# A change to a kernel

A Trainium2 kernel in raw Bass. Each change is traced through the code before it is run; then its result is given, and at the end why.

## The inputs

From the reference program:

~~~python
D_MODEL = 2048
BATCH = 1
SEQ = 512
DEPTH = 1
CHUNK = 64
N_PREV_CHUNKS = 8
BAND = (N_PREV_CHUNKS + 1) * CHUNK
ATTN_HEADS = 8
ATTN_HEAD_DIM = 128
ATTN_WIDTH = ATTN_HEADS * ATTN_HEAD_DIM
REL_CLIP = 128
SSM_WIDTH = D_MODEL // 2
SSM_GROUP = 16
SSM_GROUPS = SSM_WIDTH // SSM_GROUP
SSM_STATE = 64
DT_MIN = 0.001
DT_MAX = 0.1
IN_SPLITS = (ATTN_WIDTH, 2 * ATTN_WIDTH, 3 * ATTN_WIDTH, 3 * ATTN_WIDTH + SSM_WIDTH,
             3 * ATTN_WIDTH + SSM_WIDTH + D_MODEL)
IN_WIDTH = 3 * ATTN_WIDTH + SSM_WIDTH + 2 * D_MODEL
PEER_HEADS = 8
PEER_NKEYS = 128
PEER_EXPERTS = PEER_NKEYS * PEER_NKEYS
PEER_HALF = 128
PEER_QDIM = 2 * PEER_HALF
PEER_TOPK = 16
PEER_BLOCK = 128
PLE_DIM = 256
LN_EPS = 1e-5
kernel_name = "hybrid_chunk_attn_s5_peer_deepnorm"
~~~

The reference program's inputs, by name, type and shape:

~~~text
x: float32 [1, 512, 2048]
p: float32 [1, 1, 512, 256]
ln_in_g: float32 [2048]
ln_in_b: float32 [2048]
w_in: float32 [1, 2048, 8192]
attn_rel_bias: float32 [1, 8, 257]
ssm_lam_re: float32 [1, 64, 64]
ssm_lam_im: float32 [1, 64, 64]
ssm_log_dt: float32 [1, 64]
ssm_b_re: float32 [1, 64, 64, 16]
ssm_b_im: float32 [1, 64, 64, 16]
ssm_c_re: float32 [1, 64, 16, 64]
ssm_c_im: float32 [1, 64, 16, 64]
ssm_d: float32 [1, 64, 16]
w_ssm_glu: float32 [1, 1024, 1024]
w_attn_up: float32 [1, 1024, 2048]
w_ssm_up: float32 [1, 1024, 2048]
w_mix_out: float32 [1, 2048, 2048]
ln1_g: float32 [1, 2048]
ln1_b: float32 [1, 2048]
w_peer_q: float32 [1, 2048, 2048]
peer_sub_keys: float32 [1, 8, 2, 128, 128]
peer_u: float32 [1, 16384, 2048]
peer_v: float32 [1, 16384, 2048]
ple_w_in: float32 [1, 256, 2048]
ple_norm_g: float32 [1, 2048]
ple_w_gate: float32 [1, 2048, 2048]
ln2_g: float32 [1, 2048]
ln2_b: float32 [1, 2048]
~~~

## The kernel

This version passes the check below. Parts that the changes do not touch are left out, as marked.

~~~python
import concourse.bass as bass
import numpy as np
from concourse import mybir
F32 = mybir.dt.float32
F32R = mybir.dt.float32r
U32 = mybir.dt.uint32
ALU = mybir.AluOpType
ACT = mybir.ActivationFunctionType
AX = mybir.AxisListType
P = 128
S = 512
D = 2048
TT = S // P
DC = D // P
HEADS, DH = 8, 128
W2 = 1024
WC = W2 // P
GROUPS, GCH, ST = 64, 16, 64
LC = 8
NC = S // LC
CB_G = 8
CB_Q = CB_G // 2
QN = GROUPS // 2
RH, NK, TOPK = 8, 128, 16
# ... lines 25 to 32 stand in the diff
PAIRS = SB // 2
LAST_ORDER = ((0, 0), (0, 1), (1, 0), (1, 1), (0, 2), (1, 2))
# ... lines 35 to 43 left out
SL = 2048
HALF = SL // 2
N_IN = 64
N_GLU = 4
N_UP = 16
N_OUT, N_Q, N_GATE = 16, 16, 16
N_U, N_V = 128, 128
AT_GLU = N_IN
AT_UP = AT_GLU + N_GLU
AT_OUT = AT_UP + N_UP
AT_Q = AT_OUT + N_OUT
AT_GATE = AT_Q + N_Q
AT_U = AT_GATE + N_GATE
AT_V = AT_U + N_U
N_SLABS = AT_V + N_V
BLK_GLU = N_IN + 1
BLK_UP = BLK_GLU + 2 * N_GLU
BLK_OUT = BLK_UP + 2 * N_UP
# ... lines 62 to 68 stand in the diff
ROUND = 1.5 * 2.0**23
PI_F32 = 3.1415925
# ... lines 71 to 82 left out
        last = eng.scalar_tensor_tensor(o_im, ta, -1.0, tb, ALU.mult, ALU.subtract)
    else:
        last = eng.tensor_tensor(o_im, ta, tb, ALU.add)
    eng.drain()
    return last
def build_trunk(nc, x, p_t, vecs, weights, band_ext, lam_re, lam_im, log_dt, b_in, c_in, d_skip,
                keys_t, ple_w, out):
    kb = 1024
    base = 1152
    ring_at, a_at = base, base + 48 * kb
    c_at = a_at + 64 * kb
    k_at = c_at + 32 * kb
    w_at = k_at + 2 * kb
    def sb(name, shape, at, dt=F32):
        return nc.alloc_sbuf_tensor_at(name, shape, dt, offset=int(at))
    def w(name, shape, at_kb, dt=F32):
        return sb(name, shape, w_at + at_kb * kb, dt)
    raw = [sb(f"raw{i}", [P, SL], ring_at + 8 * kb * i) for i in range(2)]
    whi = [sb(f"whi{i}", [P, SL], ring_at + 16 * kb + 8 * kb * i, F32R) for i in range(2)]
# ... lines 102 to 162 left out
    res = sb("res", [P, TT, D], a_at)
# ... lines 164 to 170 left out
    h1_hi = w("h1_hi", [P, DC, S], 0, F32R)
    h1_lo = w("h1_lo", [P, DC, S], 32, F32R)
# ... lines 173 to 178 left out
    mt = [w(f"mt{i}", [P, S], 70 + 2 * i) for i in range(2)]
# ... lines 180 to 210 left out
    act_in = [sb(f"act_in{k}", [P, 4, SD], a_at + (32 + 12 * k) * kb) for k in range(2)]
    gate_in = [sb(f"gate_in{k}", [P, 4, SD], a_at + (38 + 12 * k) * kb) for k in range(2)]
    ew_hi = [[sb(f"ew_hi0{k}", [P, 4, SD], c_at + 12 * k * kb, F32R) for k in range(2)],
             [w("ew_hi10", [P, 4, SD], 24, F32R), w("ew_hi11", [P, 4, SD], 54, F32R)]]
    ew_lo = [[sb(f"ew_lo0{k}", [P, 4, SD], c_at + (6 + 12 * k) * kb, F32R) for k in range(2)],
# ... lines 216 to 221 stand in the diff
    cell_f = w("cell_f", [P, PICKS], 67)
    cell_u = w("cell_u", [P, PICKS], 67.5, U32)
# ... lines 224 to 226 left out
    ln2_g = w("ln2_g", [P, D], 32)
    ln2_b = w("ln2_b", [P, D], 40)
    ps = [nc.alloc_psum_tensor(f"bank{i}", [P, S], F32) for i in range(8)]
    ps_p, ps_s, ps_t, ps_x, ps_y = ps[0:2], ps[2:4], ps[4:6], ps[6], ps[7]
    ps_pt = [ps_t[0], ps_t[1], ps_s[0], ps_s[1]]
# ... lines 232 to 237 stand in the diff
    act_d = dram("act_d", [SB, P, 4, SD])
    gates_d = dram("gates_d", [SB, 4, P, SD])
    act_last_d = dram("act_last_d", [EB, P, P])
    v_rows_d = dram("v_rows_d", [SB, 4, P, 4, 512])
    band_d = dram("band_d", [HEADS, P, 2 * P])
    y_d = dram("y_d", [P, CB_G, NC])
    sem = {}
    def sm(name):
        sem[name] = nc.alloc_semaphore(name)
        return sem[name]
    raw_landed = [sm("raw_landed0"), sm("raw_landed1")]
    hi_made, lo_made, blk_done, evac = sm("hi_made"), sm("lo_made"), sm("blk_done"), sm("evac")
# ... lines 250 to 258 left out
    turn_hi, turn_lo, h0_stored = sm("turn_hi"), sm("turn_lo"), sm("h0_stored")
# ... lines 260 to 263 left out
    k_zeroed, k_stored, toep_landed = sm("k_zeroed"), sm("k_stored"), sm("toep_landed")
# ... lines 265 to 269 left out
    g_stored = [sm("g_stored0"), sm("g_stored1")]
# ... lines 271 to 274 left out
    mt_turned, mt_used = sm("mt_turned"), sm("mt_used")
# ... lines 276 to 278 left out
    picks_made, exps_made, places_made = sm("picks_made"), sm("exps_made"), sm("places_made")
    zeros_made, zeros_laid = sm("zeros_made"), sm("zeros_laid")
    gate_placed = [sm(f"gate_placed{t}") for t in range(TD)]
    act_stored = [sm("act_stored0"), sm("act_stored1")]
# ... lines 283 to 285 left out
    branch_made = sm("branch_made")
    rows_laid, tables_made = sm("rows_laid"), sm("tables_made")
# ... lines 288 to 293 stand in the diff
    def wait_tile(engine, first, t):
        if t in POOL_TILES[first]:
            engine.wait_ge(pool_h_ready, pool_count(first) + POOL_TILES[first].index(t) + 1)
# ... lines 297 to 302 stand in the diff
            queue.dma_start(v_rows_d[bass.ds(sbn, 1), :, :, c, :].rearrange("a i p n -> p (a i) n"),
                            weights[bass.ds(AT_V + 4 * sbn + c, 1), :, :].rearrange("a p (i n) -> (a p) i n", i=4)
                            ).then_inc(rows_laid, 16)
        @block.sync
        def _(sp):
            def load_slab(n, slot):
                sp.wait_ge(lo_made, 2 * n + 1)
                sp.dma_start(raw[slot][:, :], weights[bass.ds(n, 1), :, :].rearrange("a p n -> (a p) n")
                             ).then_inc(raw_landed[slot], 16)
# ... lines 312 to 370 left out
            sp.wait_ge(merged, DC + 1)
# ... lines 372 to 388 left out
            with sp.Fori(AT_Q // 2 + 1, AT_GATE // 2 + 1) as j:
                for s in range(2):
                    load_slab(2 * j + s, s)
            sp.wait_ge(zeros_made, 1)
            with sp.Fori(0, N_GATE // 2) as j:
                for s in range(2):
                    load_slab(AT_GATE + 2 + 2 * j + s, s)
# ... lines 396 to 441 stand in the diff
                if second:
                    sp.wait_ge(ew_made, 8 * (J + 1) + 1)
# ... lines 444 to 452 left out
            for h in range(2):
                sp.wait_ge(act_stored[h], 32 * (EB // 2) + 16)
# ... lines 455 to 461 left out
            for nth, t in enumerate(LN2_ORDER):
                sp.wait_ge(h_ready, 2 * TT - pool_count(2) + nth + 1)
                sp.dma_start(out[t * P:(t + 1) * P, :], res[:, t, :]).then_inc(out_stored, 16)
# ... lines 465 to 467 left out
        def _(pool):
# ... lines 469 to 475 left out
                               pattern=[[-1, P]], channel_multiplier=1).then_inc(ident_made, 1)
            pool.sem_inc(lo_made, 3)
# ... lines 478 to 484 stand in the diff
                pool.drain()
                pool.tensor_tensor(out_, prm[:, 19, :], b, op1)
# ... lines 487 to 509 left out
            def low_part(j, slot):
                for half in range(2):
                    part = slice(half * HALF, (half + 1) * HALF)
                    pool.wait_ge(hi_made, 4 * j + 2 * slot + half + 1)
                    pool.tensor_tensor(wlo[slot][:, part], raw[slot][:, part],
                                       whi[slot][:, part].bitcast(F32), ALU.subtract).then_inc(lo_made, 1)
# ... lines 516 to 556 left out
            def low_parts(first, end):
                with pool.Fori(first, end) as j:
                    for slot in range(2):
                        low_part(j, slot)
            def biases(b, first):
                for n, t in enumerate(POOL_TILES[first]):
                    pool.wait_ge(gained, pool_count(first) + n + 1)
# ... lines 564 to 570 stand in the diff
            for k in range(PICKS):
                for t in range(TD):
# ... lines 573 to 580 left out
            def gather_acts(batch):
                for k in range(8 * batch, 8 * batch + 8):
                    pool.indirect_dma_start(out=act_p[:, k:k + 1], out_offset=None, in_=cells_d,
                                            in_offset=bass.IndirectOffsetOnAxis(ap=cell_u[:, k:k + 1], axis=0)
                                            ).then_inc(act_landed, 16)
            def gather_row(k):
                pool.indirect_dma_start(out=row[k % ROWS][:, :], out_offset=None, in_=experts_d,
                                        in_offset=bass.IndirectOffsetOnAxis(ap=expert_u[:, k:k + 1], axis=0)
# ... lines 589 to 594 stand in the diff
            gather_acts(0)
            for k in range(1, PICKS):
# ... lines 597 to 603 left out
        def _(act):
            copy = ACT.Copy
            def normalise(tiles, first, t, nth=None):
                act.wait_ge(rstd_ready, TT * first + (t if nth is None else nth) + 1)
                act.activation(tiles[:, t, :], tiles[:, t, :], ACT.Identity, bias=shift[:, t:t + 1],
                               scale=rstd[:, t:t + 1]).then_inc(xn_ready, 1)
            def std_of(first, t, nth=None):
                act.wait_ge(var_ready, TT * first + (t if nth is None else nth) + 1)
# ... lines 612 to 615 left out
            def turned_hi(dst, first):
                for t in range(TT):
                    for g in range(4):
                        act.wait_ge(turned, 16 * (first - 1) + 4 * t + g + 1)
                        act.activation(dst[:, 4 * g:4 * g + 4, t * P:(t + 1) * P],
                                       ps[4 * (t % 2) + g][:, :].rearrange("p (c t) -> p c t", c=4),
                                       copy).then_inc(turn_hi, 1)
# ... lines 623 to 628 left out
            def first_hi(slot, half):
                act.wait_ge(raw_landed[slot], 16)
                part = slice(half * HALF, (half + 1) * HALF)
# ... lines 632 to 653 left out
            def head(i, begins):
                def split_next(b):
                    nxt = b + 1
                    slot = nxt % 2
                    act.wait_ge(raw_landed[slot], 16 * (4 * i + nxt // 2 + 1))
                    act.wait_ge(blk_done, 8 * i + b + 1)
                    for half in range(2):
                        cols = slice(half * HALF, (half + 1) * HALF)
# ... lines 662 to 751 left out
            def next_hi(at, j, s, used_sem, used):
                slot = (s + 1) % 2
                act.wait_ge(raw_landed[slot], 16 * (at // 2 + j + 1 + s))
                act.wait_ge(used_sem, used)
                for half in range(2):
                    part = slice(half * HALF, (half + 1) * HALF)
# ... lines 758 to 786 left out
            for t in range(TT):
                act.dma_start(res[:, t, :], h0_d[t]).then_inc(res_landed, 16)
            def projections(at, blk0, o0, func, start=0, end=DC // 2, more=None):
                with act.Fori(start, end) as j:
                    for s in range(2):
                        o = 2 * j + s
                        next_hi(at, j, s, blk_done, blk0 + o)
                        act.wait_ge(blk_done, blk0 + o + 1)
                        act.wait_ge(mt_turned, o0 + o + 1)
                        act.activation(mt[s][:, :], ps_p[s][:, :], func).then_inc(evac, 1)
# ... lines 797 to 799 left out
            def embedding_out(q):
                t, c = q // 4, q % 4
                act.wait_ge(pw_done, q + 1)
                act.activation(emb[:, t, c * 512:(c + 1) * 512], ps[2 + q % 2][:, :], copy).then_inc(pw_evac, 1)
# ... lines 804 to 813 left out
            def squares(o):
                act.drain()
                act.activation(junk[:, :], emb[:, :, :].rearrange("p t d -> p (t d)")[:, bass.ds(o * 1024, 1024)],
                               ACT.Square, accum_out=sq_sum[:, bass.ds(o, 1)]).then_inc(sq_made, 1)
            projections(AT_Q, BLK_Q, N_OUT, copy, 0, DC // 4, squares)
            projections(AT_Q, BLK_Q, N_OUT, copy, DC // 4, DC // 2)
# ... lines 820 to 857 stand in the diff
                        act.activation(whi[slot][:, part], raw[slot][:, part], copy).then_inc(hi_made, 1)
                    if last:
                        continue
                    for b in ((0, 1) if m == 0 else (m + 1,) if m < 7 else ()):
                        act.wait_ge(ew_mul, 8 * J + b + 1)
                        act.activation(ew_hi[nxt][b // 4][:, b % 4, :], ew[:, b % 4, :], copy).then_inc(ew_hi_made, 1)
# ... lines 864 to 872 left out
        def _(pe):
            def block_of(bank, slot, n, rhs_hi, rhs_lo, chunk_ready=None, by_dve=None):
                if by_dve is not None:
                    pe.wait_ge(dve_lo_made, by_dve + 1)
                for half in range(2):
                    if by_dve is None:
                        pe.wait_ge(lo_made, 2 * n + half + 4)
                    for c in range(8 * half, 8 * half + 8):
                        cols = slice(c * P, (c + 1) * P)
                        if chunk_ready is not None:
                            chunk_ready(c)
                        pe.matmul(bank[:, :], whi[slot][:, cols], rhs_hi[:, c, :], start=c == 0, stop=False)
                        pe.matmul(bank[:, :], whi[slot][:, cols], rhs_lo[:, c, :], start=False, stop=False)
                        last = pe.matmul(bank[:, :], wlo[slot][:, cols], rhs_hi[:, c, :], start=False,
                                         stop=c == DC - 1)
                last.then_inc(blk_done, 1)
# ... lines 889 to 912 left out
            def first_block():
                for c in range(DC):
                    if c % 8 == 0:
                        pe.wait_ge(lo_made, c // 8 + 4)
                    cols = slice(c * P, (c + 1) * P)
# ... lines 918 to 1020 left out
            def two_blocks(n, slot, blk, rhs, pieces=False):
                for half in range(2):
# ... lines 1023 to 1026 left out
                    hi, lo = rhs[half]
                    for c in range(WC):
                        if pieces and c % 2 == 0:
                            pe.wait_ge(split_lo_made, c // 2 + 1)
                        part = slice(half * HALF + c * P, half * HALF + (c + 1) * P)
# ... lines 1032 to 1043 left out
            def projections(at, blk0, o0, rhs_hi, rhs_lo, second, chunk_ready=None):
# ... lines 1045 to 1047 left out
                def then(o, s):
                    pe.wait_ge(evac, blk0 + o - BLK_GLU + 3)
                    pe.wait_ge(mt_used, o0 + o + 1)
                    second(o, s).then_inc(mt_turned, 1)
# ... lines 1052 to 1072 left out
            for q in range(16):
# ... lines 1074 to 1076 left out
                for k in range(2):
                    last = pe.matmul(ps[2 + q % 2][:, :], p_sb[:, k, t * P:(t + 1) * P],
                                     pw_sb[:, k, c * 512:(c + 1) * 512], start=k == 0, stop=k == 1)
                last.then_inc(pw_done, 1)
            pe.wait_ge(pw_evac, 16)
# ... lines 1082 to 1096 stand in the diff
                    if c == 1:
                        pe.wait_ge(evac, BLK_V - BLK_GLU + 2)
                    in_turn = [(k, t) for k in range(2) for t in range(TD)]
# ... lines 1100 to 1106 stand in the diff
                        for b in range(4):
                            rows = slice(t * P, (t + 1) * P)
                            part = slice(b * 512, (b + 1) * 512)
                            pe.matmul(bank[:, :], hi[:, b, rows], whi[k][:, part], start=k == 0 and b == 0, stop=False)
# ... lines 1111 to 1120 left out
        def _(dve):
            def tt(o, a, b, op):
                return dve.tensor_tensor(o, a, b, op)
            def quarter(tiles, t, c):
                dve.bn_stats(stat[:, t, c, :], tiles[:, t, c * 512:(c + 1) * 512])
            def variance(t):
                dve.bn_aggr(mv[:, t, :], stat[:, t, :, :].rearrange("p a b -> p (a b)"))
                dve.drain()
                dve.tensor_scalar(std[:, t:t + 1], mv[:, t, 1:2], EPS, None, ALU.add).then_inc(var_ready, 1)
            def scale(first, t, nth=None):
                dve.wait_ge(std_ready, TT * first + (t if nth is None else nth) + 1)
# ... lines 1132 to 1135 left out
            def gain(tiles, g, first, t, nth=None):
                dve.wait_ge(xn_ready, TT * (first - 1) + (t if nth is None else nth) + 1)
# ... lines 1138 to 1163 left out
            def ts(o, a, s0, s1, op0, op1=None):
# ... lines 1165 to 1427 left out
            with dve.Fori(0, RH) as j:
# ... lines 1429 to 1451 left out
                at = bass.ds(j * TOPK, TOPK)
# ... lines 1453 to 1462 left out
            with dve.Fori(0, RH) as j:
                at, one, two = bass.ds(j * TOPK, TOPK), bass.ds(2 * j, 1), bass.ds(2 * j + 1, 1)
# ... lines 1465 to 1489 left out
            dve.wait_ge(zeros_laid, 16 * SB)
# ... lines 1491 to 1497 left out
            def weighted(p):
                return tt(ew[:, p % 4, :], act_in[p // 4][:, p % 4, :], gate_in[p // 4][:, p % 4, :], ALU.mult)
            def weighted_lo(nxt, p):
# ... lines 1501 to 1510 stand in the diff
                weighted(p)
                dve.drain()
# ... lines 1513 to 1529 stand in the diff
                tt(part, part, ps[4 * ((c + 1) % 2) + t][:, :], ALU.add).then_inc(v_added, 1)
            def pick_weights(J):
                dve.wait_ge(act_landed, 128 * (J + 1))
                at = slice(8 * J, 8 * J + 8) if isinstance(J, int) else bass.ds(8 * J, 8)
                tt(w_now[:, :], act_p[:, at], gate_p[:, at], ALU.mult)
            def add_pick(J, i):
                dve.drain()
                dve.wait_ge(row_landed[i % ROWS], 16 * (8 // ROWS * J + i // ROWS + 1))
                dve.scalar_tensor_tensor(res[:, TD, :], row[i % ROWS][:, :], w_now[:, i:i + 1], res[:, TD, :],
                                         ALU.mult, ALU.add).then_inc(row_used, 1)
# ... lines 1540 to 1571 left out
            J = PAIRS - 1
# ... lines 1573 to 1659 left out
~~~

## The check

Each version is built for the chip and then run in the instruction-level simulator with its race detector on. The run must end, and the outputs must be finite and agree with the reference within bounds. A version can fail by a data race, a semaphore race, a deadlock, NaN or inf, wrong values, a read of memory that it has not written, or a refusal by the build. The simulator fills memory that was never written with NaN and refuses most reads of bytes that still belong to an earlier tile.

## Change 1, to the kernel above

~~~diff
--- before.py
+++ after.py
@@ -25,8 +25,7 @@
 EB = NK
 SB = EB // 4
 GATES_AT = 2
-DVE_FROM = 12
-AUX_AT, EW_AT = 96, 108
+U_PLAIN, U_LATE = 16, 12
 TD = TT - 1
 SD = TD * P
 SB_EARLY = HEADS
@@ -62,7 +61,15 @@
 BLK_Q = BLK_OUT + N_OUT
 BLK_GATE = BLK_Q + N_Q
 BLK_U = BLK_GATE + N_GATE
-BLK_V = BLK_U + N_U
+BLK_V = BLK_U + U_PLAIN + U_LATE
+FAST = (N_U - U_PLAIN - U_LATE) // 2
+FAST_G = FAST // 2
+RAW_FAST = AT_U // 2 + U_PLAIN // 2
+RAW_LATE = RAW_FAST + FAST_G
+RAW_V = RAW_LATE + U_LATE // 2
+HI_LATE = 2 * (AT_U + U_PLAIN)
+ALL_PRODUCTS = 7 + 7 * FAST
+HN = S // 2
 TWO_PI_1 = 6.28125
 TWO_PI_2 = float(np.round((2 * np.pi - TWO_PI_1) * 2.0**19) / 2.0**19)
 TWO_PI_3 = float(2 * np.pi - TWO_PI_1 - TWO_PI_2)
@@ -216,6 +223,25 @@
              [w("ew_lo10", [P, 4, SD], 48, F32R), w("ew_lo11", [P, 4, SD], 60, F32R)]]
     ew = sb("ew", [P, 4, SD], c_at + 24 * kb)
     row = [sb("row0", [P, D], a_at + 56 * kb)] + [w(f"row{i}", [P, D], 8 * (i - 1)) for i in range(1, ROWS)]
+    def block_sb(name, at, dt=F32):
+        return sb(name, [P, HALF], at, dt)
+    x_raw = [sb(f"x_raw{i}", [P, SL], a_at + (48 + 8 * i) * kb) for i in range(2)]
+    prod_at = [(ring_at + 16 * kb, ring_at + 32 * kb), (ring_at + 20 * kb, ring_at + 36 * kb),
+               (c_at, c_at + 4 * kb), (c_at + 8 * kb, c_at + 12 * kb), (c_at + 20 * kb, c_at + 24 * kb),
+               (ring_at + 24 * kb, ring_at + 40 * kb), (ring_at + 28 * kb, ring_at + 44 * kb)]
+    p_hi = [block_sb(f"p_hi{k}", at[0], F32R) for k, at in enumerate(prod_at)]
+    p_lo = [block_sb(f"p_lo{k}", at[1], F32R) for k, at in enumerate(prod_at)]
+    p_sum = [block_sb(f"p_sum{k}", at[1]) for k, at in enumerate(prod_at)]
+    t_at = [a_at + 48 * kb, a_at, a_at + 16 * kb, a_at + 32 * kb]
+    t_hi = [sb(f"t_hi{n}", [P, WC, HN], at, F32R) for n, at in enumerate(t_at)]
+    t_lo = [sb(f"t_lo{n}", [P, WC, HN], at + 8 * kb, F32R) for n, at in enumerate(t_at)]
+    t_sum = [sb(f"t_sum{n}", [P, WC, HN], at + 8 * kb) for n, at in enumerate(t_at)]
+    x1 = w("x1", [P, HN], 64)
+    x2 = w("x2", [P, HN], 65)
+    u3 = w("u3", [P, HN], 74)
+    u4 = w("u4", [P, HN], 75)
+    c_1 = sb("c_1", [P, S], c_at + 28 * kb)
+    c_2 = sb("c_2", [P, S], c_at + 16 * kb)
     zeros = w("zeros", [P, SD], 66)
     expert_f = w("expert_f", [P, PICKS], 66)
     expert_u = w("expert_u", [P, PICKS], 66.5, U32)
@@ -232,6 +258,8 @@
     def dram(name, shape):
         return nc.dram_tensor(name, shape, F32, kind="Internal").ap()
     h0_d = dram("h0_d", [TT, P, D])
+    res_d = dram("res_d", [TT, P, D])
+    h12_d = dram("h12_d", [2, P, WC, HN])
     gate_d = dram("gate_d", [2 * DC, P, S])
     u_d = dram("u_d", [P, LC, NC])
     k_d = dram("k_d", [GCH, CB_G, (2 * LC - 1) * GCH])
@@ -288,6 +316,11 @@
     act_landed, row_used = sm("act_landed"), sm("row_used")
     row_landed = [sm(f"row_landed{i}") for i in range(ROWS)]
     dve_lo_made = sm("dve_lo_made")
+    x_raw_landed = [sm("x_raw_landed0"), sm("x_raw_landed1")]
+    res_stored, res_back, h12_stored, h12_back = sm("res_stored"), sm("res_back"), sm("h12_stored"), sm("h12_back")
+    t_summed, t_rounded, t_made, t1_moved = sm("t_summed"), sm("t_rounded"), sm("t_made"), sm("t1_moved")
+    summed, prod_hi, prod_lo, prod_done = sm("summed"), sm("prod_hi"), sm("prod_lo"), sm("prod_done")
+    x1_made, outs_added, e_made = sm("x1_made"), sm("outs_added"), sm("e_made")
     ew_mul, ew_hi_made = sm("ew_mul"), sm("ew_hi_made")
     def pool_count(first):
         return sum(len(POOL_TILES[n]) for n in range(first))
@@ -297,6 +330,16 @@
         else:
             others = [u for u in range(TT) if u not in POOL_TILES[first]]
             engine.wait_ge(h_ready, TT * first - pool_count(first) + others.index(t) + 1)
+    def fast_raw(h, i):
+        return raw[i] if h == 0 else x_raw[i]
+    def fast_quarters(h):
+        return (fast_raw(h, 0)[:, 0:HALF], fast_raw(h, 0)[:, HALF:], fast_raw(h, 1)[:, 0:HALF],
+                fast_raw(h, 1)[:, HALF:])
+    def wait_fast_raw(engine, g, h, i):
+        if h == 0:
+            engine.wait_ge(raw_landed[i], 16 * (RAW_FAST + g + 1))
+        else:
+            engine.wait_ge(x_raw_landed[i], 16 * (g + 1))
     block = nc.Block()
     with block:
         def lay_rows(queue, sbn, c):
@@ -396,46 +439,74 @@
                 for z in range(4):
                     sp.dma_start(gates_d[bass.ds(4 * j + z, 1)].rearrange("a b p t -> p (a b) t"),
                                  zeros[:, :].unsqueeze(1).to_broadcast([P, 4, SD])).then_inc(zeros_laid, 16)
-            with sp.Fori(AT_U // 2 + 1, (AT_U + DVE_FROM + 2) // 2) as j:
-                for s in range(2):
-                    load_slab(2 * j + s, s)
-            def load_expert_keys(n, slot):
-                sp.wait_ge(dve_lo_made, n - 2 - DVE_FROM + 1)
-                sp.dma_start(raw[slot][:, :], weights[bass.ds(AT_U + n, 1), :, :].rearrange("a p n -> (a p) n")
-                             ).then_inc(raw_landed[slot], 16)
-            with sp.Fori((DVE_FROM + 2) // 2, AUX_AT // 2) as j:
-                for s in range(2):
-                    load_expert_keys(2 * j + s, s)
+            saves = ([(res_d[t], res[:, t, :], res_stored) for t in range(TT)]
+                     + [(h12_d[n], tile[:, 0:WC, HN:].bitcast(F32), h12_stored) for n, tile in enumerate((h1_hi, h1_lo))])
+            sp.wait_ge(turn_lo, 16)
+            for n in range(2, U_PLAIN + 2):
+                load_slab(AT_U + n, n % 2)
+                if 4 <= n < 10:
+                    to, of, stored = saves[n - 4]
+                    if n == 4:
+                        sp.wait_ge(picks_made, 1)
+                    sp.dma_start(to, of).then_inc(stored, 16)
+            def load_fast(n, h, i):
+                sp.dma_start(fast_raw(h, i)[:, :], weights[bass.ds(n, 1), :, :].rearrange("a p n -> (a p) n")
+                             ).then_inc(raw_landed[i] if h == 0 else x_raw_landed[i], 16)
+            def load_pair(g, h):
+                for i in range(2):
+                    sp.wait_ge(prod_lo, 14 * g + 7 * h + 5 + 2 * i)
+                    load_fast(AT_U + U_PLAIN + 4 + 4 * g + 2 * h + i, h, i)
+            sp.wait_ge(t1_moved, 1)
+            for i in range(2):
+                load_fast(AT_U + U_PLAIN + 2 + i, 1, i)
+            with sp.Fori(0, FAST_G - 1) as g:
+                for h in range(2):
+                    load_pair(g, h)
+            load_pair(FAST_G - 1, 0)
+            sp.wait_ge(h12_stored, 32)
+            sp.wait_ge(prod_done, ALL_PRODUCTS - 3)
+            for n, tile in enumerate((h1_hi, h1_lo)):
+                sp.dma_start(tile[:, 0:WC, HN:].bitcast(F32), h12_d[n]).then_inc(h12_back, 16)
+            def load_late(n):
+                sp.wait_ge(dve_lo_made, n - 2 + 1)
+                sp.dma_start(raw[n % 2][:, :],
+                             weights[bass.ds(AT_V - U_LATE + n, 1), :, :].rearrange("a p n -> (a p) n")
+                             ).then_inc(raw_landed[n % 2], 16)
             def load_aux(sbn, k):
                 sp.dma_start(act_in[k][:, :, :], act_d[bass.ds(sbn, 1)].rearrange("a p b t -> (a p) b t")
                              ).then_inc(aux_landed[k], 16)
                 sp.dma_start(gate_in[k][:, :, :], gates_d[bass.ds(sbn, 1)].rearrange("a b p t -> p (a b) t")
                              ).then_inc(aux_landed[k], 16)
+            load_late(2)
             for t in range(TD):
                 sp.wait_ge(gate_placed[t], 16 * PICKS)
             for h in range(2):
                 sp.wait_ge(act_stored[h], 32 * 8 + 16)
+            sp.wait_ge(prod_done, ALL_PRODUCTS)
             load_aux(0, 0)
+            load_late(3)
             load_aux(1, 1)
-            with sp.Fori(AUX_AT // 2, (EW_AT + 8) // 2) as j:
-                for s in range(2):
-                    load_expert_keys(2 * j + s, s)
+            sp.wait_ge(res_stored, 16 * TT)
+            for t in range(TT):
+                load_late(4 + t)
+                sp.dma_start(res[:, t, :], res_d[t]).then_inc(res_back, 16)
+            load_late(8)
+            load_late(9)
             sp.wait_ge(ew_made, 4 + 1)
             load_aux(2, 0)
-            with sp.Fori((EW_AT + 8) // 2, N_U // 2) as j:
-                for s in range(2):
-                    load_expert_keys(2 * j + s, s)
+            load_late(10)
+            load_late(11)
             sp.wait_ge(ew_made, 8 + 1)
             load_aux(3, 1)
-            load_expert_keys(N_U, 0)
+            load_late(U_LATE)
             def expert_slab(J, m):
                 sp.dma_start(raw[m % 2][:, :],
                              weights[bass.ds(AT_V + 8 * J + 4 * (m % 2) + m // 2, 1), :, :].rearrange("a p n -> (a p) n")
                              ).then_inc(raw_landed[m % 2], 16)
             def load_expert_slab(J, m):
-                sp.wait_ge(dve_lo_made, N_U - DVE_FROM + 8 * J + m - 1)
+                sp.wait_ge(dve_lo_made, U_LATE + 8 * J + m - 1)
                 expert_slab(J, m)
-            sp.wait_ge(dve_lo_made, N_U - DVE_FROM)
+            sp.wait_ge(dve_lo_made, U_LATE)
             expert_slab(0, 1)
             def expert_pair(J, second, first, follows):
                 load_expert_slab(J, 2)
@@ -478,7 +549,8 @@
             for counter, credits in ((evac, 2), (mt_turned, 2), (mt_used, 2), (v_added, 2 * TD), (blk_done, 1),
                                      (ef_made, 1), (max_made, 1), (pv_done, 1),
                                      (glu_made, 1), (merged, 1), (ew_made, 1), (v_done, 1), (g_stored[0], 16),
-                                     (g_stored[1], 16), (k_stored, 16), (act_stored[0], 16), (act_stored[1], 16)):
+                                     (g_stored[1], 16), (k_stored, 16), (act_stored[0], 16), (act_stored[1], 16),
+                                     (prod_done, 7), (outs_added, 14), (e_made, 4)):
                 pool.sem_inc(counter, credits)
             def scalar_then(out_, a, scalar, b, op0, op1):
                 pool.tensor_scalar(prm[:, 19, :], a, scalar, None, op0)
@@ -564,7 +636,7 @@
                     pool.tensor_tensor(res[:, t, :], res[:, t, :], b[:, :], ALU.add).then_inc(pool_h_ready, 1)
             low_parts(2, AT_Q // 2)
             biases(ln_b, 1)
-            low_parts(AT_Q // 2, (AT_U + DVE_FROM) // 2)
+            low_parts(AT_Q // 2, (AT_U + U_PLAIN) // 2)
             places_d = gates_d.rearrange("a b p t -> (a b p t)").unsqueeze(1)
             pool.wait_ge(places_made, 1)
             pool.wait_ge(zeros_laid, 16 * SB)
@@ -589,6 +661,7 @@
                                         ).then_inc(row_landed[k % ROWS], 16)
             pool.wait_ge(tables_made, 1)
             pool.wait_ge(rows_laid, 16 * N_V)
+            pool.wait_ge(prod_done, ALL_PRODUCTS)
             gather_row(0)
             for h in range(2):
                 pool.wait_ge(act_stored[h], 32 * (EB // 2) + 16)
@@ -820,38 +893,118 @@
             act.wait_ge(ms_ready, 1)
             act.activation(sq_tot[:, :], sq_tot[:, :], ACT.Sqrt).then_inc(rms_ready, 1)
             projections(AT_GATE, BLK_GATE, N_OUT + N_Q, ACT.Sigmoid)
-            def experts(j, lays=True):
+            def expert_hi(slot, landed):
+                act.wait_ge(raw_landed[slot], 16 * landed)
+                for half in range(2):
+                    part = slice(half * HALF, (half + 1) * HALF)
+                    act.activation(whi[slot][:, part], raw[slot][:, part], copy).then_inc(hi_made, 1)
+            def store_acts(j, s):
+                e = 4 * j + s
+                act.drain()
+                act.dma_start(act_d[bass.ds(j, 1), :, s, :].rearrange("a p t -> (a p) t"),
+                              mt[s % 2][:, 0:SD]).then_inc(act_stored[s % 2], 16)
+                act.dma_start(act_last_d[bass.ds(e, 1), :, :].rearrange("a p t -> (a p) t"),
+                              mt[s % 2][:, SD:S]).then_inc(act_stored[s % 2], 16)
+            def expert_out(j, s, blk):
+                act.wait_ge(blk_done, blk + 1)
+                act.wait_ge(mt_turned, N_OUT + N_Q + N_GATE + 2)
+                act.wait_ge(act_stored[s % 2], 32 * (2 * j + s // 2) + 16)
+                act.activation(mt[s % 2][:, :], ps_p[s % 2][:, :], ACT.Gelu_apprx_tanh).then_inc(evac, 1)
+                store_acts(j, s)
+            def experts(j, lasts=False):
                 for s in range(4):
                     e = 4 * j + s
-                    slot = (s + 1) % 2
-                    act.wait_ge(raw_landed[slot], 16 * (AT_U // 2 + 2 * j + (s + 1) // 2 + 1))
-                    act.wait_ge(blk_done, BLK_U + e)
-                    for half in range(2):
-                        part = slice(half * HALF, (half + 1) * HALF)
-                        act.activation(whi[slot][:, part], raw[slot][:, part], copy).then_inc(hi_made, 1)
-                    act.wait_ge(blk_done, BLK_U + e + 1)
-                    act.wait_ge(mt_turned, N_OUT + N_Q + N_GATE + 2)
-                    act.wait_ge(act_stored[s % 2], 32 * (2 * j + s // 2) + 16)
-                    act.activation(mt[s % 2][:, :], ps_p[s % 2][:, :], ACT.Gelu_apprx_tanh).then_inc(evac, 1)
-                    act.drain()
-                    act.dma_start(act_d[bass.ds(j, 1), :, s, :].rearrange("a p t -> (a p) t"),
-                                  mt[s % 2][:, 0:SD]).then_inc(act_stored[s % 2], 16)
-                    act.dma_start(act_last_d[bass.ds(e, 1), :, :].rearrange("a p t -> (a p) t"),
-                                  mt[s % 2][:, SD:S]).then_inc(act_stored[s % 2], 16)
-                    if lays:
-                        lay_rows(act, j + SB_EARLY, s)
+                    if lasts and s == 3:
+                        first_products()
+                    else:
+                        act.wait_ge(blk_done, BLK_U + e)
+                        expert_hi((s + 1) % 2, AT_U // 2 + 2 * j + (s + 1) // 2 + 1)
+                    expert_out(j, s, BLK_U + e)
+                    lay_rows(act, j + SB_EARLY, s)
+                    if lasts and s < 2:
+                        for n in ((2, 1), (3, 0))[s]:
+                            act.wait_ge(t_summed, {2: 1, 1: 2, 3: 3, 0: 4}[n])
+                            act.activation(t_hi[n][:, :, :], t_sum[n][:, :, :], copy).then_inc(t_rounded, 1)
+            def round_product(k, of):
+                act.activation(p_hi[k][:, :], of, copy).then_inc(prod_hi, 1)
+            def round_sum(k, g, h):
+                act.wait_ge(summed, 8 * g + 4 * h + {2: 1, 1: 2, 3: 3, 6: 4}[k])
+                act.wait_ge(prod_done, 14 * g + 7 * h + k + 1)
+                round_product(k, fast_quarters(h)[2] if k == 6 else p_sum[k][:, :])
+            def round_quarter(k, g, h):
+                of, i = {0: (0, 0), 4: (1, 0), 5: (3, 1)}[k]
+                wait_fast_raw(act, g, h, i)
+                act.wait_ge(prod_done, 14 * g + 7 * h + k + 1)
+                round_product(k, fast_quarters(h)[of])
+            def first_products():
+                act.wait_ge(blk_done, BLK_U + U_PLAIN - 1)
+                round_quarter(0, 0, 0)
+                for k in (2, 1, 3):
+                    round_sum(k, 0, 0)
+                round_quarter(4, 0, 0)
+            def block_out(i, g, h):
+                act.wait_ge(outs_added, 14 * g + 7 * h + (21, 20)[i])
+                act.wait_ge(act_stored[i], 32 * (U_PLAIN // 2 + 2 * g + h) + 16)
+                act.activation(mt[i][:, :], (c_1, c_2)[i][:, :], ACT.Gelu_apprx_tanh).then_inc(e_made, 1)
+                store_acts(U_PLAIN // 4 + g, 2 * h + i)
+            def fast_pair(g, h, begins=False, ends=False, lays=True):
+                bank = ps[4:8] if h == 0 else ps[0:4]
+                done = 14 * g + 7 * h + 7
+                ng, nh = (g, 1) if h == 0 else (g + 1, 0)
+                round_sum(6, g, h)
+                if not begins:
+                    block_out(0, *((g - 1, 1) if h == 0 else (g, 0)))
+                act.wait_ge(prod_done, done + 1)
+                act.wait_ge(outs_added, 14 * g + 7 * h + 12)
+                act.activation(x1[:, :], bank[0][:, 0:HN], copy).then_inc(x1_made, 1)
+                if begins:
+                    act.wait_ge(t_made, 4)
+                    act.activation(h1_hi[:, 0:WC, HN:], t_hi[0][:, :, :], copy)
+                    act.activation(h1_lo[:, 0:WC, HN:], t_lo[0][:, :, :], copy).then_inc(t1_moved, 1)
+                if not ends:
+                    round_quarter(0, ng, nh)
+                    for k in (2, 1, 3):
+                        round_sum(k, ng, nh)
+                if ends:
+                    act.wait_ge(prod_done, done + 2)
+                    expert_hi(0, RAW_LATE + 1)
+                else:
+                    round_quarter(4, ng, nh)
+                    round_quarter(5, ng, nh)
+                block_out(1, g, h)
+                if lays:
+                    for i in range(2):
+                        lay_rows(act, U_PLAIN // 4 + g + SB_EARLY, 2 * h + i)
             with act.Fori(0, GATES_AT - 1) as j:
                 experts(j)
             act.wait_ge(picks_made, 1)
             act.activation(sel_g[:, :, :], sel_g[:, :, :], ACT.Exp).then_inc(exps_made, 1)
-            with act.Fori(GATES_AT - 1, SB - SB_EARLY) as j:
+            with act.Fori(GATES_AT - 1, U_PLAIN // 4 - 1) as j:
                 experts(j)
-            with act.Fori(SB - SB_EARLY, SB) as j:
-                experts(j, False)
+            experts(U_PLAIN // 4 - 1, True)
+            act.wait_ge(blk_done, BLK_U + U_PLAIN)
+            round_quarter(5, 0, 0)
+            for h in range(2):
+                fast_pair(0, h, h == 0)
+            with act.Fori(1, SB - SB_EARLY - U_PLAIN // 4) as g:
+                for h in range(2):
+                    fast_pair(g, h)
+            with act.Fori(SB - SB_EARLY - U_PLAIN // 4, FAST_G - 1) as g:
+                for h in range(2):
+                    fast_pair(g, h, lays=False)
+            for h in range(2):
+                fast_pair(FAST_G - 1, h, ends=h == 1, lays=False)
+            block_out(0, FAST_G - 1, 1)
+            with act.Fori(0, U_LATE // 4) as j:
+                for s in range(4):
+                    n = 4 * j + s
+                    act.wait_ge(blk_done, BLK_U + U_PLAIN + n)
+                    expert_hi((s + 1) % 2, RAW_LATE + 2 * j + (s + 1) // 2 + 1)
+                    expert_out(j + SB - U_LATE // 4, s, BLK_U + U_PLAIN + n)
             def expert_pair(J, nxt, last):
                 for m in range(7 if last else 8):
                     slot = (m + 1) % 2
-                    act.wait_ge(raw_landed[slot], 16 * (AT_V // 2 + 4 * J + (m + 1) // 2 + 1))
+                    act.wait_ge(raw_landed[slot], 16 * (RAW_V + 4 * J + (m + 1) // 2 + 1))
                     act.wait_ge(v_done, TD * (8 * J + m) + 1)
                     for half in range(2):
                         part = slice(half * HALF, (half + 1) * HALF)
@@ -1082,15 +1235,53 @@
             turn(res, 1)
             projections(AT_Q, BLK_Q, N_OUT, h1_hi, h1_lo, key_scores, turned_ready(1))
             projections(AT_GATE, BLK_GATE, N_OUT + N_Q, h1_hi, h1_lo, turn_block)
-            def experts(j, by_dve):
+            def experts(j, late):
                 for s in range(4):
                     e = 4 * j + s
-                    pe.wait_ge(evac, BLK_U + e - BLK_GLU + 1)
-                    block_of(ps_p[s % 2], s % 2, AT_U + e, h1_hi, h1_lo, None, e - DVE_FROM if by_dve else None)
-            with pe.Fori(0, DVE_FROM // 4) as j:
+                    pe.wait_ge(evac, BLK_U + (U_PLAIN if late else 0) + e - BLK_GLU + 1)
+                    block_of(ps_p[s % 2], s % 2, AT_U + e, h1_hi, h1_lo, None, e if late else None)
+            with pe.Fori(0, U_PLAIN // 4) as j:
                 experts(j, False)
-            with pe.Fori(DVE_FROM // 4, SB) as j:
+            def product(region, k, right):
+                hi, lo = right
+                for c in range(WC):
+                    cols = slice(c * P, (c + 1) * P)
+                    pe.matmul(region, p_hi[k][:, cols], hi[:, c, :], start=c == 0, stop=False)
+                    pe.matmul(region, p_hi[k][:, cols], lo[:, c, :], start=False, stop=False)
+                    last = pe.matmul(region, p_lo[k][:, cols], hi[:, c, :], start=False, stop=c == WC - 1)
+                last.then_inc(prod_done, 1)
+            b_11, b_21, b_22, t_1 = ([tile[:, cs, ts] for tile in (h1_hi, h1_lo)] for cs, ts in (
+                (slice(0, WC), slice(0, HN)), (slice(WC, DC), slice(0, HN)), (slice(WC, DC), slice(HN, S)),
+                (slice(0, WC), slice(HN, S))))
+            t_2, t_3, t_4 = ((t_hi[n], t_lo[n]) for n in (1, 2, 3))
+            def fast_pair(g, h, begins=False):
+                p_lo_at = 14 * g + 7 * h
+                bank = ps[4:8] if h == 0 else ps[0:4]
+                pe.wait_ge(outs_added, 14 * g + 7 * h + 7)
+                for k, right in enumerate((b_11, t_2, t_3, t_1, b_21, t_4, b_22)):
+                    if begins and k == 1:
+                        pe.wait_ge(t_made, 4)
+                    if begins and k == 3:
+                        pe.wait_ge(t1_moved, 1)
+                    pe.wait_ge(prod_lo, p_lo_at + k + 1)
+                    if k == 4:
+                        pe.wait_ge(x1_made, 2 * g + h + 1)
+                    elif k > 4:
+                        pe.wait_ge(outs_added, 14 * g + 7 * h + 10 + k)
+                    product(bank[k % 4][:, HN * (k // 4):HN * (k // 4 + 1)], k, right)
+            pe.wait_ge(mt_used, N_OUT + N_Q + N_GATE + 2)
+            pe.wait_ge(evac, BLK_U + U_PLAIN - BLK_GLU + 1)
+            fast_pair(0, 0, True)
+            pe.wait_ge(evac, BLK_U + U_PLAIN - BLK_GLU + 2)
+            fast_pair(0, 1)
+            with pe.Fori(1, FAST_G) as g:
+                for h in range(2):
+                    fast_pair(g, h)
+            pe.wait_ge(h12_back, 32)
+            pe.wait_ge(outs_added, 7 * FAST + 13)
+            with pe.Fori(0, U_LATE // 4) as j:
                 experts(j, True)
+            pe.wait_ge(outs_added, 7 * FAST + 14)
             def expert_pair(J, now, last):
                 pe.wait_ge(ew_made, 8 * (J + 1) + 1)
                 for c in range(4):
@@ -1100,7 +1291,7 @@
                     for k, t in LAST_ORDER if last and c == 3 else in_turn:
                         bank = ps[4 * ((c + 1) % 2) + t]
                         if t == 0:
-                            pe.wait_ge(dve_lo_made, N_U - DVE_FROM + 8 * J + 2 * c + k + 1)
+                            pe.wait_ge(dve_lo_made, U_LATE + 8 * J + 2 * c + k + 1)
                         if k == 0:
                             pe.wait_ge(v_added, TD * (4 * J + c) + t + 1)
                         hi, lo = ew_hi[now][k], ew_lo[now][k]
@@ -1501,10 +1692,10 @@
                 hi, lo = ew_hi[nxt][p // 4], ew_lo[nxt][p // 4]
                 tt(lo[:, p % 4, :], ew[:, p % 4, :], hi[:, p % 4, :].bitcast(F32), ALU.subtract).then_inc(ew_made, 1)
             def low_part_of(n, slot):
-                dve.wait_ge(hi_made, 2 * AT_U + 2 * n + 2)
+                dve.wait_ge(hi_made, HI_LATE + 2 * n + 2)
                 tt(wlo[slot][:, :], raw[slot][:, :], whi[slot][:, :].bitcast(F32), ALU.subtract).then_inc(dve_lo_made, 1)
             def low_part(J, m):
-                low_part_of(N_U + 8 * J + m, m % 2)
+                low_part_of(U_LATE + 8 * J + m, m % 2)
             def first_weights(p):
                 if p % 4 == 0:
                     dve.wait_ge(aux_landed[p // 4], 32)
@@ -1513,17 +1704,118 @@
                 dve.tensor_copy(ew_hi[0][p // 4][:, p % 4, :], ew[:, p % 4, :])
                 dve.drain()
                 weighted_lo(0, p)
-            with dve.Fori(DVE_FROM // 2, EW_AT // 2) as j:
-                for s in range(2):
-                    low_part_of(2 * j + s, s)
+            b_11, b_12, b_21, b_22 = ([tile[:, cs, ts].bitcast(F32) for tile in (h1_hi, h1_lo)] for cs, ts in (
+                (slice(0, WC), slice(0, HN)), (slice(0, WC), slice(HN, S)), (slice(WC, DC), slice(0, HN)),
+                (slice(WC, DC), slice(HN, S))))
+            s_1, s_2, s_3, s_4 = (t_sum[n][:, :, :] for n in range(4))
+            dve.wait_ge(res_stored, 16 * TT)
+            tt(s_1, b_12[0], b_12[1], ALU.add)
+            dve.drain()
+            tt(s_3, b_22[0], s_1, ALU.subtract)
+            tt(s_1, s_1, b_11[0], ALU.subtract)
+            dve.drain()
+            tt(s_3, s_3, b_22[1], ALU.add).then_inc(t_summed, 1)
+            dve.drain()
+            tt(s_2, s_3, b_11[0], ALU.add)
+            dve.drain()
+            tt(s_2, s_2, b_11[1], ALU.add).then_inc(t_summed, 1)
+            dve.drain()
+            tt(s_4, b_21[0], s_2, ALU.subtract)
+            dve.drain()
+            tt(s_4, s_4, b_21[1], ALU.add).then_inc(t_summed, 1)
+            tt(s_1, s_1, b_11[1], ALU.subtract).then_inc(t_summed, 1)
+            dve.drain()
+            for nth, n in enumerate((2, 1, 3, 0)):
+                dve.wait_ge(t_rounded, nth + 1)
+                tt(t_lo[n][:, :, :], t_sum[n][:, :, :], t_hi[n][:, :, :].bitcast(F32), ALU.subtract).then_inc(t_made, 1)
+            HI_ORDER = (0, 2, 1, 3, 4, 5, 6)
+            def product_lo(k, g, h):
+                a11, a12, a21, a22 = fast_quarters(h)
+                dve.wait_ge(prod_hi, 14 * g + 7 * h + HI_ORDER.index(k) + 1)
+                dve.wait_ge(prod_done, 14 * g + 7 * h + k + 1)
+                of = {0: a11, 4: a12, 5: a22, 6: a21}[k] if k in (0, 4, 5, 6) else p_sum[k][:, :]
+                tt(p_lo[k][:, :], of, p_hi[k][:, :].bitcast(F32), ALU.subtract).then_inc(prod_lo, 1)
+            def sums_2_1(g, h):
+                a11, a12, a21, a22 = fast_quarters(h)
+                for i in range(2):
+                    wait_fast_raw(dve, g, h, i)
+                dve.wait_ge(prod_done, 14 * g + 7 * h + 3)
+                tt(p_sum[2][:, :], a11, a21, ALU.subtract).then_inc(summed, 1)
+                dve.drain()
+                tt(p_sum[1][:, :], a22, p_sum[2][:, :], ALU.subtract).then_inc(summed, 1)
+                dve.drain()
+            def sums_3_6(g, h):
+                a11, a12, a21, a22 = fast_quarters(h)
+                dve.wait_ge(prod_done, 14 * g + 7 * h + 4)
+                tt(p_sum[3][:, :], p_sum[1][:, :], a11, ALU.add).then_inc(summed, 1)
+                tt(a21, a12, p_sum[1][:, :], ALU.subtract).then_inc(summed, 1)
+                dve.drain()
+            def out_12(g, h):
+                bank = ps[4:8] if h == 0 else ps[0:4]
+                dve.wait_ge(prod_done, 14 * g + 7 * h + 14)
+                tt(c_1[:, HN:], u4[:, :], bank[2][:, HN:], ALU.add).then_inc(outs_added, 1)
+            def fast_pair(g, h, begins=False, ends=False):
+                bank = ps[4:8] if h == 0 else ps[0:4]
+                done = 14 * g + 7 * h + 7
+                ng, nh = (g, 1) if h == 0 else (g + 1, 0)
+                if not begins:
+                    out_12(*((g - 1, 1) if h == 0 else (g, 0)))
+                product_lo(6, g, h)
+                if not ends:
+                    product_lo(0, ng, nh)
+                dve.wait_ge(x1_made, 2 * g + h + 1)
+                dve.wait_ge(prod_done, done + 2)
+                tt(x2[:, :], x1[:, :], bank[1][:, 0:HN], ALU.add).then_inc(outs_added, 1)
+                dve.drain()
+                dve.wait_ge(prod_done, done + 3)
+                tt(u3[:, :], x2[:, :], bank[2][:, 0:HN], ALU.add).then_inc(outs_added, 1)
+                dve.drain()
+                if not ends:
+                    sums_2_1(ng, nh)
+                dve.wait_ge(prod_done, done + 4)
+                dve.wait_ge(e_made, 4 * g + 2 * h + 3)
+                tt(c_2[:, HN:], u3[:, :], bank[3][:, 0:HN], ALU.add).then_inc(outs_added, 1)
+                tt(u4[:, :], x2[:, :], bank[3][:, 0:HN], ALU.add).then_inc(outs_added, 1)
+                if not ends:
+                    sums_3_6(ng, nh)
+                    for k in (1, 2, 3):
+                        product_lo(k, ng, nh)
+                else:
+                    low_part_of(0, 0)
+                dve.wait_ge(prod_done, done + 5)
+                dve.wait_ge(e_made, 4 * g + 2 * h + 4)
+                tt(c_1[:, 0:HN], x1[:, :], bank[0][:, HN:], ALU.add).then_inc(outs_added, 1)
+                if not ends:
+                    product_lo(4, ng, nh)
+                dve.wait_ge(prod_done, done + 6)
+                tt(c_2[:, 0:HN], u3[:, :], bank[1][:, HN:], ALU.add).then_inc(outs_added, 1)
+                if not ends:
+                    product_lo(5, ng, nh)
+            dve.wait_ge(blk_done, BLK_U + U_PLAIN - 1)
+            sums_2_1(0, 0)
+            product_lo(0, 0, 0)
+            sums_3_6(0, 0)
+            for k in (1, 2, 3, 4):
+                product_lo(k, 0, 0)
+            dve.wait_ge(blk_done, BLK_U + U_PLAIN)
+            product_lo(5, 0, 0)
+            for h in range(2):
+                fast_pair(0, h, h == 0)
+            with dve.Fori(1, FAST_G - 1) as g:
+                for h in range(2):
+                    fast_pair(g, h)
+            for h in range(2):
+                fast_pair(FAST_G - 1, h, ends=h == 1)
+            out_12(FAST_G - 1, 1)
+            for n in range(1, 3):
+                low_part_of(n, n % 2)
             for p in range(8):
-                low_part_of(EW_AT + p, p % 2)
+                low_part_of(3 + p, (3 + p) % 2)
                 first_weights(p)
             dve.drain()
-            with dve.Fori((EW_AT + 8) // 2, N_U // 2) as j:
-                for s in range(2):
-                    low_part_of(2 * j + s, s)
+            low_part_of(U_LATE - 1, (U_LATE - 1) % 2)
             low_part(0, 0)
+            dve.wait_ge(res_back, 16 * TT)
             def evacuate(J, c, t, done):
                 dve.wait_ge(v_done, TD * (8 * J + 2 * c) + done + 1)
                 part = res[:, t, c * 512:(c + 1) * 512]
~~~

### Trace

1. Hunks in order.
   - Constants: `U_PLAIN, U_LATE = 16, 12`, so FAST = 50, FAST_G = 25, BLK_V = BLK_U + 28, ALL_PRODUCTS = 357.
   - SBUF names: x_raw, p_hi/p_lo/p_sum, t_hi/t_lo/t_sum, x1, x2, u3, u4, c_1, c_2.
   - DRAM: res_d, h12_d. New semaphores and fast_raw helpers.
   - SP: plain loads with saves, fast loads, restores, late loads.
   - Pool: credits 7, 14 and 4, a shorter low_parts, one more wait before gather_row(0).
   - ACT: roundings, x1, t_1 move, block_out.
   - PE: seven products per pair.
   - DVE: T sums, A sums, output sums, late low parts.

2. Is the algebra right? p_sum[2] = a11-a21 and p_sum[1] = a22-a11+a21. p_sum[3] = a21+a22, and the new a21 = a12-p_sum[1].
   Right sides: s_1 = b12-b11, s_3 = b22-b12, s_2 = s_3+b11, s_4 = b21-s_2.
   Then c_1 left = k0+k4 and c_1 right = k0+k1+k3+k6. c_2 left = k0+k1+k2+k5 and c_2 right = k0+k1+k2+k3. With s_4 negated these are the four quarters of two blocks, so the values hold.

3. Do raw loads count out? load_slab runs to AT_U+17, giving AT_U/2+9 per slot; `RAW_FAST + g + 1` at g=0 is AT_U/2+9.
   The trip g=0, h=0 loads AT_U+20, AT_U+21, the next h=0 pair. g=23, h=1 loads AT_U+114, AT_U+115, the last pair. load_pair(24, 0) loads AT_U+116, AT_U+117, which are late blocks 0 and 1.
   Late slot 0 holds n=0,2,...,12, seven loads, and the last expert_hi waits for RAW_LATE+7. These agree.

4. Can a raw slot be overwritten early? `14 * g + 7 * h + 5 + 2 * i`: DVE makes lows 0,1,2,3,4,5,6. Raw 0 (a11, a12) is last read by low 4, count 5; raw 1 (a22, a21) by low 6, count 7. ACT rounds each quarter before its low. Closed by prod_lo.

5. prod_done starts at 7, so for pair q `14*g+7*h+k+1` means product k of pair q-1.
   sums_2_1 waits +3 before writing p_sum[2] and p_sum[1]; sums_3_6 waits +4 for p_sum[3]. ACT's hi order 0,2,1,3,4,5,6 equals HI_ORDER. summed goes 2,1,3,6 as in the map.
   First trip: p_sum[1] lies in wlo[0], and `blk_done, BLK_U + U_PLAIN - 1` means block 14, slot 0's last user. Products 5 and 6 lie in slot 1; round_quarter(5) waits for block 15. Safe.

6. PSUM. Pair q waits `outs_added` 7q+7, which with 14 credits is all seven sums of pair q-2, the same banks.
   k=4 shares bank 0 with x1 and waits x1_made q+1. k=5 waits 7q+15 (x2 has read bank 1). k=6 waits 7q+16 (u3 has read bank 2).
   The start flag of the second half clears bits, not data, by the Trainium skill's PSUM page, and the first half no longer accumulates. Pair 1 waits evac of block 15 before using ps[0:4]. No conflict; each DVE sum has one PSUM input.

7. c_1, c_2, x1, mt. e_made 2q+3 is block_out(1) of q-1, and 2q+4 is block_out(0) of q-1. x1 waits 7q+12, the fifth sum of q-1, its last reader.
   mt slots have 8+q stores behind them, as `U_PLAIN // 2 + 2 * g + h` says. Last pair: outs_added 364 is needed and 14+350 arrive.

8. Is there a cycle? ACT in pair q needs summed(next) from DVE. DVE needs x1_made, products 1 to 4, and e_made 2q+3 and 2q+4, all earlier in ACT's order.
   PE k=3 of pair 0 waits t1_moved, which ACT gives after product 0 and t_made 4. SP at n=4 waits picks_made after loading slab 4, which experts(0) needs. The loads wait for no later step. No cycle is seen; DVE lines 1491 to 1497 are left out.

9. Late phase. HI_LATE + 2n + 2 fits, since slab 16 skips expert_hi. expert_hi(0) waits done+2, freeing whi[0] (products 0 and 1). expert_hi(1) follows block_out(0, 24, 1), which needs all 357.
   `ew` runs from c+24 to c+30 KiB over c_1 at c+28. first_weights(2) comes after low_part_of(3), whose hi ACT makes after reading c_1. Ordered.
   load_late(4) needs three lows, load_late(11) ten, load_late(12) eleven; each is made before the block that needs the load.

10. Space: u4 ends at 1152 + 146·1024 + 76·1024 = 228480 bytes, under 224 KiB = 229376 by 896. mt already starts above 208 KiB. Earlier users of w+64..66 and w+74..76, of the c region and of a+32..64 are in left-out lines, so nothing is concluded there.

11. The t region: res (a..a+32 KiB) is overwritten by t_sum[1] and t_sum[2]. `dve.wait_ge(res_stored, 16 * TT)` stands first and covers the four res stores. x_raw over t_1 waits t1_moved. The aux loads and res restores wait prod_done 357. gather_row(0) over x_raw[1] waits the same.

12. h12: SP issues saves[4] and saves[5] after slabs 8 and 9: DMAs reading `tile[:, 0:WC, HN:]` of h1_hi and h1_lo, incrementing h12_stored. Who overwrites those bytes? ACT in the first fast pair:
    `act.activation(h1_hi[:, 0:WC, HN:], t_hi[0][:, :, :], copy)` and the same for h1_lo.
    Does ACT wait for the saves? It waits prod_done 8, outs_added 12 (already met by 14 credits) and t_made 4. t_made comes from DVE, which waited res_stored, the four earlier DMAs, not h12_stored. prod_done 8 shows that PE has finished reading h1, not that the DMA has.

13. Could another chain cover it? The only wait is `sp.wait_ge(h12_stored, 32)`, after load_pair(24, 0). SP's earlier path waits lo_made, then t1_moved, which ACT increments at the overwrite itself.
    Slabs 10 to 17 are issued later on SP's queue and ACT waits for their landing. The Trainium skill's DMA page says that completion is not FIFO per issuing engine, and makes the full semaphore the author's ordering. It does say that a later descriptor's completion on one SDMA engine's queue means earlier ones have finished reading. That could protect the bytes in time, as all these copies span 128 partitions, but it is no semaphore edge. So the save's read and ACT's write are unordered by any wait. If the save lost, h12_d would hold T1 and the late blocks would be wrong.

14. Restoring h1: SP waits 354, so product 3 of the last pair has finished with t_1, and PE waits h12_back 32. That side is ordered.

15. Weighing. Counts, banks, algebra and the late hand-over close. The open access is ACT's move of t_1 into h1 against the two h12 saves, with no wait on h12_stored between. A detector going by semaphores should report it; one crediting queue order on reads could let it by, since many later loads are awaited. Left-out buffer positions add some risk of the same kind. The forecast is a data race on h1_hi/h1_lo, with moderate confidence.

Verdict before the run: it fails with a data race (chance of passing: 36 in 100).

### Result

The version failed with a data race.

~~~text
RaceCondition: Single-core race (core 0)
READ(u4_222) without proper synchronization with prior op WRITE(u4_222) which is DVE instruction #2537, but this READ is only synchronized with DVE instructions through #2535.
Prior Instruction I-13009 : DVE TensorTensor out=[dt.float32@u4_222_set:[[256, 128], [1, 256]]] in=[dt.float32@x2_220_set:[[256, 128], [1, 256]], dt.float32@bank3_set:[[512, 128], [1, 256]]] op=AluOpType.add  update:S[outs_added]++1
Current Instruction I-13018 : DVE TensorTensor wait:S[prod_done]>=357 out=[dt.float32@c_1_223_set+256:[[512, 128], [1, 256]]] in=[dt.float32@u4_222_set:[[256, 128], [1, 256]], dt.float32@bank2_set+256:[[512, 128], [1, 256]]] op=AluOpType.add  update:S[outs_added]++1
~~~

## Trying a fix

The message names a read of `u4` in `out_12` (I-13018, `prod_done` 357, the last product) that is synchronized with DVE only through #2535, while the `u4` sum, I-13009, is DVE #2537. In `fast_pair` the last drain before that sum follows `u3`; then come `c_2[:, HN:]` and `u4`. In every pair but the last, `sums_3_6` ends in `dve.drain()` before the next `out_12`. The change's `ends` branch replaces `sums_3_6` by `low_part_of(0, 0)`, which has none, and neither have the two left-hand sums after it. `prod_done` comes from PE and orders no DVE write. A repair must supply a drain between the last `u4` write and its reader. Before the final `out_12` it covers just that hand-over. The other printed reads of `x2`, `u3`, `p_sum`, `a21` and `t_sum` already have a drain.

~~~diff
--- before.py
+++ after.py
@@ -1807,4 +1807,5 @@
             for h in range(2):
                 fast_pair(FAST_G - 1, h, ends=h == 1)
+            dve.drain()
             out_12(FAST_G - 1, 1)
             for n in range(1, 3):
~~~

The drain lets the `u4` write finish before `out_12` reads it, and it waits on nothing but earlier DVE work, so it adds no cycle and changes no count or space. Semaphore totals still close: 364 for `outs_added`, 357 for `prod_done`. The risk is a second fault after this point, in the late blocks, the `ew` writes over `c_1`, or left-out users of the reused regions. The printed hand-overs there look ordered, so a pass is likely. Chance of passing: 82 in 100.

The patched version passed the check.

The run confirms that the patched version passes; it was not run on a chip. The drain cures the fault; standing after the two left-hand sums, it also waits for those, and a place straight after the `u4` sum would do. It gives up nothing of the change. "orders no DVE write" is false: PE's seventh product waited for `outs_added`, so its `prod_done` carries order as far as `u3`, not to `u4`. "A repair must supply a drain" is too strict: a DVE wait for `outs_added` 363 before the last `out_12` counts the `u4` sum and would order the read too; that was not run.

## Why change 1 failed

Program order on DVE does not order a read after a write: the rule comes from the message. The order that the wait does carry stops short. PE's seventh product of the last pair waited `outs_added` 359 (343 + 16), which with 14 credits covers x2 and u3; the `u4` sum brings 361. Before the change neither `u4` nor `out_12` existed.

On a chip harm is unlikely: the low part and the left halves of `c_1` and `c_2` stand between write and read, and the Trainium skill's Vector page measured that one intervening DVE op removes the stale read. That page also says AWS's compiler treats such a pair as needing a semaphore. Chip behaviour here: not run.

The trace in hindsight. The outcome was foreseen by a wrong cause: steps 12 to 15 blamed the h12 saves. The patched version has those lines unchanged and the check accepts them.

Step 13 is false in "unordered by any wait": ACT waits `raw_landed` for slabs issued after the saves on SP's queue, 16 * (RAW_FAST + 1) on both slots before the move. Within one ring a later packet's write comes after an earlier packet's read, and these copies all span 128 partitions. Step 12 leaves those waits out of its list. Its "PE has finished reading h1" holds only for the quarter that ACT overwrites, since later products read `b_21` and `b_22` from h1.

Step 7 went through c_1, c_2, x1 and mt but left out u4, and no step paired the u4 write with `out_12` in the `ends` branch; this was the deciding place. Step 1 is false in "a shorter low_parts": the end of Pool's loop moves from `(AT_U + DVE_FROM) // 2` with 12 to `(AT_U + U_PLAIN) // 2` with 16, so it is two trips longer. Steps 8 and 10 rested on left-out lines. The pass settles for the check the doubts on buffers and deadlock; for the chip it settles nothing.

To carry over. When a peeled last iteration skips a helper, check which `dve.drain()` went with it, and for each later same-engine read check that another drain, or a wait that carries order from the write, stands between.
